# A change to a kernel

A Trainium2 kernel in raw Bass. Each change is traced through the code before it is run; then its result is given, and at the end why.

## The inputs

From the reference program:

~~~python
D_MODEL = 2048
BATCH = 1
SEQ = 512
DEPTH = 1
DEC_BATCH = 8
DEC_SEQ = 4
PAST_LEN = 4096
PAGE_SIZE = 128
HEAD_DIM = 128
N_META = 16
H_ATT = D_MODEL // 256
H_CONV = D_MODEL // 512
H_MLSTM = D_MODEL // 512
D_ATT = H_ATT * HEAD_DIM
D_CONV = H_CONV * HEAD_DIM
D_MLSTM = H_MLSTM * HEAD_DIM
D_MIX = D_ATT + D_CONV + D_MLSTM
CONV_WIDTH = 3
D_FF = 4 * D_MODEL
Q_BLOCK = 128
CHUNK = 128
D_IN = 3 * D_ATT + 3 * D_CONV + 4 * D_MLSTM + 2 * H_MLSTM
ALPHA = (2 * DEPTH) ** 0.25
BETA_INIT = (8 * DEPTH) ** -0.25
SB_SCALE = HEAD_DIM ** -0.5
SB_BIAS_INIT = -6.0
MLSTM_K_SCALE = HEAD_DIM ** -0.5
LN_EPS = 1e-5
RMS_EPS = 1e-6
kernel_name = 'hymba_sb_conv_mlstm_step'
_drawn_inputs = setup_inputs
def setup_inputs(seed: int = 0) -> dict:
    key = jax.random.key(seed)
    ks = jax.random.split(key, 23)
    f32 = jnp.float32
    n_pages = PAST_LEN // PAGE_SIZE
    n_phys = (DEC_BATCH * n_pages * 5) // 4
    def nrm(k, shape, scale=1.0):
        return jax.random.normal(k, shape, f32) * scale
    page_table = jax.random.permutation(ks[4], n_phys)[: DEC_BATCH * n_pages]
    page_table = page_table.reshape(DEC_BATCH, n_pages).astype(jnp.int32)
    return {
        'x_prompt': nrm(ks[0], (BATCH, SEQ, D_MODEL)),
        'x_sample': nrm(ks[1], (DEC_BATCH, DEC_SEQ, D_MODEL)),
        'cache_k': nrm(ks[2], (DEPTH, n_phys, PAGE_SIZE, H_ATT, HEAD_DIM)),
        'cache_v': nrm(ks[3], (DEPTH, n_phys, PAGE_SIZE, H_ATT, HEAD_DIM)),
        'page_table': page_table,
        'state_conv': nrm(ks[5], (DEPTH, DEC_BATCH, CONV_WIDTH - 1, D_CONV)),
        'state_C': nrm(ks[6], (DEPTH, DEC_BATCH, H_MLSTM, HEAD_DIM, HEAD_DIM), 0.1),
        'state_n': nrm(ks[7], (DEPTH, DEC_BATCH, H_MLSTM, HEAD_DIM), 0.1),
        'state_m': nrm(ks[8], (DEPTH, DEC_BATCH, H_MLSTM)),
        'meta_tokens': nrm(ks[9], (N_META, D_MODEL)),
        'w_in': nrm(ks[10], (DEPTH, D_MODEL, D_IN), D_MODEL ** -0.5),
        'sb_bias': SB_BIAS_INIT + nrm(ks[22], (DEPTH, H_ATT), 0.1),
        'conv_w': nrm(ks[11], (DEPTH, CONV_WIDTH, D_CONV), CONV_WIDTH ** -0.5),
        'b_i': nrm(ks[12], (DEPTH, H_MLSTM), 0.1),
        'b_f': 3.0 + nrm(ks[13], (DEPTH, H_MLSTM), 0.5),
        'g_mix': 1.0 + nrm(ks[14], (DEPTH, D_MIX), 0.05),
        'w_out': nrm(ks[15], (DEPTH, D_MIX, D_MODEL), BETA_INIT * D_MIX ** -0.5),
        'ln1_g': 1.0 + nrm(ks[16], (DEPTH, D_MODEL), 0.05),
        'ln1_b': nrm(ks[17], (DEPTH, D_MODEL), 0.02),
        'w_up': nrm(ks[18], (DEPTH, D_MODEL, D_FF), D_MODEL ** -0.5),
        'w_down': nrm(ks[19], (DEPTH, D_FF, D_MODEL), BETA_INIT * D_FF ** -0.5),
        'ln2_g': 1.0 + nrm(ks[20], (DEPTH, D_MODEL), 0.05),
        'ln2_b': nrm(ks[21], (DEPTH, D_MODEL), 0.02),
    }
def setup_inputs(seed=0):
    import zlib
    import numpy as np
    out = dict(_drawn_inputs(seed))
    spreads = {}
    factors = {'ln1_b': 2.687, 'ln2_b': 2.772}
    for name, (base, spread) in spreads.items():
        noise = np.random.default_rng([zlib.crc32(name.encode()), seed]).standard_normal(out[name].shape)
        drawn = base * np.exp(spread * noise) if base else spread * noise
        out[name] = __import__('jax').numpy.asarray(drawn.astype(out[name].dtype))
    for name, factor in factors.items():
        out[name] = (out[name] * factor).astype(out[name].dtype)
    return out
~~~

## The kernel

This version passes the check below. Parts that the changes do not touch are left out, as marked.

~~~python
from contextlib import ExitStack
import concourse.bass as bass
from concourse import mybir
F32 = mybir.dt.float32
F32R = mybir.dt.float32r
I32 = mybir.dt.int32
ALU = mybir.AluOpType
ACT = mybir.ActivationFunctionType
P = 128
D = 2048
KT = D // P
KH = KT // 2
NMETA, SEQ = 16, 512
TP = NMETA + SEQ
NB, NQ = 8, 4
NS = NB * NQ
T = TP + NS
HALF = T // 2
NTT = 5
TAIL = T - 4 * P
# ... lines 21 to 24 left out
HA, HC, HM = 8, 4, 4
HD = 128
NPAGE, PAGE = 32, 128
DFF = 4 * D
SCALE = HD ** -0.5
# ... lines 30 to 34 left out
U_MQ, U_MK, U_MV, U_MO = (3 * HA + 3 * HC + i * HM for i in range(4))
U_GATE = U_MO + HM
COL_GATE = U_GATE * HD
class Chain:
    def __init__(self, eng, sem, base=0):
        self.eng, self.sem, self.base, self.n = eng, sem, base, 0
    def __call__(self, ins):
        self.n += 1
        ins.then_inc(self.sem, 1)
        self.eng.wait_ge(self.sem, self.base + self.n)
# ... lines 45 to 58 left out
NSTEP = 8
# ... lines 60 to 102 left out
def phase_project(nc, dram, keep):
# ... lines 104 to 108 left out
    with ExitStack() as ctx:
        def sb(name, shape, dt=F32):
            return ctx.enter_context(nc.sbuf_tensor("prj_" + name, shape, dt))
        def sem(name):
            keep["prj_sems"].append(nc.alloc_semaphore("prj_" + name))
            return keep["prj_sems"][-1]
# ... lines 115 to 130 left out
        dec8, bias8 = cols[0:NB, 2 * NTT * HM:2 * NTT * HM + HM], cols[:, 2 * NTT * HM + HM:2 * NTT * HM + HM + HA]
# ... lines 132 to 137 left out
        prob, left = sb("prob", [P, 1024]), sb("left", [P, 1025])
# ... lines 139 to 145 left out
        G = ps("G", [P, 4, 512])
        S = ps("S", [P, 2, 512])
        O, X = ps("O", [P, 512]), ps("X", [P, 512])
        BANKS = [G[:, i, :] for i in range(4)] + [S[:, 0, :], S[:, 1, :], O[:, :], X[:, :]]
        x_in = [sem(f"x_in{i}") for i in range(NTT)]
        raw_full = [sem(f"raw_full{i}") for i in range(RAW)]
        stored = [sem(f"stored{i}") for i in range(STAGE)]
        k_in = [sem(f"k_in{i}") for i in range(2)]
        v_in = [sem(f"v_in{i}") for i in range(VR)]
        (x_ps, xh_done, xl_done, scratch_out, hi_done, lo_done, unit0_done, chunk_done, evac_done, consts, small_in, pages_in,
         table_in, kt_done, q_done, qk_done, p_done, dve, a_done, aT_ps, aT_done, av_done, o_copied, oT_ps,
         o_taken, gate_in, gate_dve, gate_act, gate_ps, gate_out, att_in) = (sem(x) for x in (
# ... lines 158 to 160 left out
        v_in += [sem(f"v_last{i}") for i in range(EXTRA)]
# ... lines 162 to 184 left out
        def _(sp):
# ... lines 186 to 217 left out
            def load_heads():
                sp.wait_ge(kt_done, NB * NSTEP)
                sp.dma_start(bias8, every_partition(dram["sb_bias"], HA)).then_inc(att_in, 16)
# ... lines 221 to 261 left out
        def _(po):
            G_ = nc.gpsimd
# ... lines 264 to 273 left out
            for quarter in range(4):
                ins = G_.iota(lane[32 * quarter:32 * (quarter + 1), :], pattern=[[0, NB * NSTEP]], base=0, channel_multiplier=1)
            ins.then_inc(consts, 1)
# ... lines 277 to 280 left out
            G_.tensor_tensor(key_rows[:, :], page_of_row[:, :], lane[:, :], ALU.add).then_inc(consts, 1)
            po.wait_ge(consts, 5)
            with nc.allow_non_contiguous_dma("128 words"):
                bias = dram["sb_bias"]
# ... lines 285 to 321 left out
        def _(pe):
# ... lines 323 to 393 left out
            def turn(b, half):
                pe.wait_ge(a_done, b + 1)
# ... lines 396 to 434 left out
        def _(ac):
# ... lines 436 to 451 left out
            def evac(u):
# ... lines 453 to 464 left out
                if U_MO <= u < U_GATE:
                    ins = A(out, banks, ACT.Sigmoid)
                else:
                    ins = A(out, banks, ACT.Copy, scale=(SCALE if U_MK <= u < U_MV else 1.0))
                ins.then_inc(evac_done, 1)
# ... lines 470 to 473 left out
            def queries(b):
# ... lines 475 to 479 left out
                for quarter in range(4):
                    for db in range(4):
# ... lines 482 to 484 left out
                        ins = A(out, qs[32 * db:32 * (db + 1), :, NQ * b:NQ * (b + 1)].rearrange("p (j g) q -> p j g q", g=2), ACT.Copy)
                ins.then_inc(q_done, 1)
            def probabilities(b, half):
# ... lines 488 to 492 left out
                A(prob[:, 512 * half:512 * (half + 1)].rearrange("p (s i r) -> p s r i", s=4, r=NR),
                  S[:, half, :].rearrange("p (s r i) -> p s r i", s=4, r=NR), ACT.Sigmoid, bias=brow[:, 0:1], scale=SCALE).then_inc(p_done, 1)
# ... lines 495 to 505 left out
            for k in range(-QCHUNK, NSLOT):
# ... lines 507 to 532 left out
                if k == TAIL_SLOT + 3:
# ... lines 534 to 536 left out
                    A(x1, lf, ACT.Ln, bias=1.0).then_inc(gate_act, 1)
# ... lines 538 to 544 left out
        def _(dv):
# ... lines 546 to 569 left out
            def kept(b, half):
# ... lines 571 to 573 left out
            def stick(b):
# ... lines 575 to 581 left out
                V.scalar_tensor_tensor(prob[:, :], prob[:, :], factor[:, 31:32], left[:, 0:1024][:, ::-1], ALU.mult, ALU.mult)\
                    .then_inc(a_done, 1)
            def take_output(b):
                dv.wait_ge(oT_ps, b + 1)
                for g in range(2):
                    src = X[:, g * HD:(g + 1) * HD].rearrange("p (j c) -> p j c", j=NJ)[:, :, NQ * g:NQ * (g + 1)]
                    ins = V.tensor_copy(o_dec[:, g:HA:2, NQ * b:NQ * (b + 1)], src)
                ins.then_inc(o_taken, 1)
# ... lines 590 to 599 left out
            def gates_scanned():
# ... lines 601 to 607 left out
                V.scalar_tensor_tensor(x1[:, 0:1], lf[:, 0:1], 0.0, ig[:, 0:1], ALU.add, ALU.max)
# ... lines 609 to 611 left out
                step(V.tensor_tensor_scan(m_run, f, x1, 0.0, ALU.add, ALU.max))
# ... lines 613 to 616 left out
                for q in range(NQ):
                    ins = V.tensor_tensor(f[:, q:NS:NQ], seg(fade, q), m0, ALU.add)
                ins.then_inc(gate_dve, 1)
# ... lines 620 to 625 left out
            for k in range(-QCHUNK, NSLOT):
# ... lines 627 to 636 left out
                if s == 5 and 0 <= b < NB:
                    kept(b, 0)
# ... lines 639 to 645 left out
def phase_mix(nc, dram, keep, rest):
    ident, ones, o_dec, g_mix, hT = keep["ident"], keep["ones"], keep["o_dec"], keep["g_mix"], keep["hT"]
    w_raw, wh0, wl0 = rest["raw"], rest["wh0"], rest["wl0"]
    prj = dram["prj_scratch"]
    with ExitStack() as ctx:
        def sb(name, shape, dt=F32):
            return ctx.enter_context(nc.sbuf_tensor("mix_" + name, shape, dt))
        def sem(name):
            return ctx.enter_context(nc.semaphore("mix_" + name))
        def ps(name, shape):
            return ctx.enter_context(nc.psum_tensor("mix_" + name, shape, F32))
        att = [[sb(f"att{s}{j}", [P, T]) for j in range(3)] for s in range(2)]
        heads = keep["heads"] + [att[h % 2] for h in range(2, HA)]
        cnv = [[sb(f"cnv{s}{j}", [P, T]) for j in range(3)] for s in range(2)]
        mls = [[sb(f"mls{s}{j}", [P, T]) for j in range(4)] for s in range(2)]
# ... lines 661 to 667 stand in the diff
        own = sb("own", [P, NS])
        not_prompt = keep["not_prompt"]
        unseen, unseen_tail = sb("unseen", [P, P], F32R), sb("unseen_tail", [TAIL, TAIL], F32R)
        mask_le, mask_tail_le = sb("mask_le", [P, P]), sb("mask_tail_le", [TAIL, TAIL])
        tn = sb("tn", [TAIL, HA])
        cols = sb("cols", [P, 2 * NTT * HM + HM + HA])
        b_col, e_col = (cols[:, i * NTT * HM:(i + 1) * NTT * HM].rearrange("p (t m) -> p t m", t=NTT) for i in range(2))
        dec8, bias8 = cols[0:NB, 2 * NTT * HM:2 * NTT * HM + HM], cols[:, 2 * NTT * HM + HM:2 * NTT * HM + HM + HA]
        gap_col, bias_not = sb("gap_col", [TAIL, 1]), sb("bias_not", [P, HA])
# ... lines 677 to 692 left out
        w_all = [shared[:, i * sum(wide):(i + 1) * sum(wide)] for i in range(2)]
        ws_all = shared[:, 2 * sum(wide):3 * sum(wide)]
# ... lines 695 to 697 left out
        kn = [kvn[i][:, 1, :, :] for i in range(2)]
        hn, vwp = kvn[0][:, 0, :, :], kvn[1][:, 0, :, :]
# ... lines 700 to 708 left out
        G = [ps(f"G{i}", [P, 2, 512]) for i in range(2)]
        B4, B5, B6, B7 = (ps(f"B{i}", [P, 512]) for i in range(4, 8))
        S45 = [B4, B5]
        AT = [G[0][:, i, :] for i in range(2)]
        KV = [G[1][:, i, :] for i in range(2)]
        N = [G[0][:, t // 3, t % 3 * (HD + 1):(t % 3 + 1) * (HD + 1)] for t in range(NTT)]
        H4 = G[0][:, 1, 2 * (HD + 1):2 * (HD + 1) + TAIL]
        SCORE = [B4[:, 0:512], B6[:, 0:wide[1]], B4[:, 0:wide[2]], B5[:, 0:wide[3]], B5[:, 64:64 + TAIL]]
        att_in = [sem(f"att_in{i}") for i in range(2)]
        cnv_in = [sem(f"cnv_in{i}") for i in range(2)]
        c0_in = [sem(f"c0_in{i}") for i in range(2)]
        kv_out = [sem(f"kv_out{i}") for i in range(2)]
        mls_in = [sem(f"mls_in{i}") for i in range(2)]
        (small_in, state_in, consts, w_in, state_ps, state_taken, cols_taken, rows_in, kvT_done, kv_act, s_done, p_done, a_done,
# ... lines 723 to 734 stand in the diff
        nc.clear_and_free_semaphores(keep["prj_sems"])
        block = ctx.enter_context(nc.Block(no_gpsimd_drain=True))
        HALVES = [slice(0, HALF_M), slice(HALF_M, TM)]
        ORDER = (4, 3, 2, 1, 0)
        ML_ORDER = (0, 4, 1, 2, 3)
        ITEMS = NTT * HA
# ... lines 741 to 786 left out
        def _(pe):
            mm, tr = nc.tensor.matmul, nc.tensor.transpose
            def turn_states():
                pe.wait_ge(state_in, 32)
                for c in range(HC):
                    tr(B7[:, 128 + c * 2 * NB:128 + (c + 1) * 2 * NB], cstate[:, c * P:(c + 1) * P], ident[0:2 * NB, 0:2 * NB])
                for m in range(HM):
                    last = tr(B7[:, 192 + m * NB:192 + (m + 1) * NB], n0nat[:, m, :], ident[0:NB, 0:NB])
                last.then_inc(state_ps, 1)
            def natural(v_T, k_T, v_bank, k_bank, tails):
# ... lines 797 to 802 left out
                last.then_inc(kvT_done, 1)
            def scores(i):
# ... lines 805 to 807 left out
                if n == 0:
# ... lines 809 to 812 left out
                    mm(S45[0][0:TAIL, 0:4 * P], q_T[:, 4 * P:T], k_T[:, 0:4 * P], start=True, stop=True)
                    mm(S45[1][0:TAIL, 0:TAIL], q_T[:, 4 * P:T], k_T[:, 4 * P:T], start=True, stop=False)
                    if i == 0:
                        pe.wait_ge(unseen_done, 1)
                    last = mm(S45[1][0:TAIL, 0:TAIL], ident_r[0:TAIL, 0:TAIL], unseen_tail[:, :], start=False, stop=True)
                else:
                    pe.wait_ge(p_done, i if n < 3 else i - 1)
                    w = (t + 1) * P
                    bank = S45[(t + 1) % 2]
                    if t > 0:
                        mm(bank[:, 0:w - P], q_T[:, t * P:w], k_T[:, 0:w - P], start=True, stop=True)
                    mm(bank[:, w - P:w], q_T[:, t * P:w], k_T[:, w - P:w], start=True, stop=False)
                    last = mm(bank[:, w - P:w], ident_r[:, :], unseen[:, :], start=False, stop=True)
                last.then_inc(s_done, 1)
            def turn(i):
# ... lines 828 to 830 left out
                pe.wait_ge(a_done, i + 1)
                if i >= 2:
                    pe.wait_ge(aT_done, i - 1)
                if n == 0:
                    pe.wait_ge(kv_act, h + 1)
                    mm(B6[:, 320:320 + NS], along_row(tn[0:TAIL, h:h + 1], P), ident[0:TAIL, NMETA:TAIL], start=True, stop=True)
                for k in range(t + 1):
                    kr = TT[k][1]
                    last = tr(AT[i % 2][0:kr, k * r:(k + 1) * r], attn[i % 3][0:r, k * P:k * P + kr], ident[0:r, 0:r])
                last.then_inc(aT_ps, 1)
            def weigh(i):
                h, n = divmod(i, NTT)
                t = ORDER[n]
                r = TT[t][1]
# ... lines 845 to 850 stand in the diff
                    pe.wait_ge(state_taken, 1)
                out = B6[:, 256:256 + TAIL] if t == 4 else B7[:, t * P:(t + 1) * P]
                for k in range(t + 1):
                    kr = TT[k][1]
                    aT = attnT4[0:kr, k, :] if t == 4 else attnT[n % 2][0:kr, k, :]
                    last = mm(out, kvn[h % 2][0:kr, 0, k, :], aT, start=(k == 0), stop=(k == t))
                last.then_inc(o_ps, 1)
            for i in range(ITEMS + 3):
                h, n = divmod(i, NTT)
                if i < ITEMS:
# ... lines 861 to 863 left out
                if 0 <= i - 2 < ITEMS:
                    turn(i - 2)
                if i < ITEMS and n == 0:
# ... lines 867 to 869 left out
                    natural(v_T, k_T, KV[0], KV[1], B6)
                if i >= 3:
                    weigh(i - 3)
            pe.wait_ge(o_free, HA)
            pe.wait_ge(tail_done, HA)
            def begin(m):
# ... lines 876 to 879 left out
                natural(v_T, k_T, KV[0], KV[1], B6)
# ... lines 881 to 888 left out
            def turn_state(m):
                pe.wait_ge(c0_in[m % 2], 16 * (m // 2 + 1))
                for b in range(NB):
                    last = tr(KV[b // 4][:, b % 4 * P:(b % 4 + 1) * P], c0[m % 2][:, b, :], ident[:, :])
# ... lines 893 to 979 left out
            for h in range(KT):
                if h >= len(SPREAD):
                    pe.wait_ge(norm_done, h - len(SPREAD) + 1)
# ... lines 983 to 988 left out
        def _(ac):
            A = nc.scalar.activation
            step = Chain(ac, act)
            def sigmoid(i):
# ... lines 993 to 997 left out
                if i >= 2:
                    ac.wait_ge(a_done, i - 1)
                if i >= 3:
                    ac.wait_ge(aT_ps, i - 2)
                seen, kept = prob[i % 2][0:r, :], attn[i % 3][0:r, :]
                if t == 4:
# ... lines 1004 to 1015 stand in the diff
                t = ORDER[n]
                r = TT[t][1]
                bank = AT[i % 2]
                ac.wait_ge(aT_ps, i + 1)
                if t == 4:
                    if h > 0:
                        ac.wait_ge(o_ps, NTT * (h - 1) + 1)
                    A(attnT4[:, 0:4, :], bank[:, 0:4 * r].rearrange("p (k r) -> p k r", k=4), ACT.Copy)
                    A(attnT4[0:r, 4, :], bank[0:r, 4 * r:5 * r], ACT.Copy).then_inc(aT_done, 1)
                else:
                    if i >= 3:
                        ac.wait_ge(o_ps, i - 1 if n >= 3 else i - 2)
                    A(attnT[n % 2][:, 0:t + 1, :], bank[:, 0:(t + 1) * P].rearrange("p (k r) -> p k r", k=t + 1),
# ... lines 1029 to 1031 left out
            A(unseen[:, :], keep["mask_lt"], ACT.Copy).then_inc(unseen_done, 1)
            ac.wait_ge(cols_taken, 1)
            for i in range(ITEMS + 3):
                h, n = divmod(i, NTT)
                if i < ITEMS:
                    sigmoid(i)
                if 0 <= i - 2 < ITEMS:
                    copy_aT(i - 2)
                if i < ITEMS and n == 0:
                    ac.wait_ge(kvT_done, h + 1)
                    if h >= 2:
                        ac.wait_ge(kv_out[h % 2], 96 * (h // 2))
# ... lines 1044 to 1056 stand in the diff
                A(sq[h % len(sq)], hT[:, h, NMETA:T], ACT.Square).then_inc(sq_done, 1)
            def exponentials(m, places):
                for n in places:
                    k = ML_ORDER[n]
                    x = w[m % 2][k][0:TT[k][1], :]
                    ac.wait_ge(e_arg, NTT * m + n + 1)
                    A(x, x, ACT.Exp).then_inc(e_done, 1)
            for m in range(HM):
                v, k_nat, wm = vn[m % 2], kn[m % 2], w[m % 2]
                ac.wait_ge(kvT_done, HA + m + 1)
                if m >= 2:
                    ac.wait_ge(cs_ps, m - 1)
                else:
                    ac.wait_ge(kv_out[m], 96 * HA // 2)
                A(v[:, 0:4, 0:HD], KV[0][:, :].rearrange("p (t d) -> p t d", t=4), ACT.Copy)
                A(v[0:TAIL, 4, 0:HD], B6[0:TAIL, 0:HD], ACT.Copy)
                A(k_nat[:, 0:4, :], KV[1][:, :].rearrange("p (t d) -> p t d", t=4), ACT.Copy)
# ... lines 1074 to 1080 left out
                if m == 2:
                    ac.wait_ge(w_in, 32)
                    A(wh0[:, :, :], w_raw[:, 0, :, :], ACT.Copy).then_inc(w_hi0, 1)
# ... lines 1084 to 1092 left out
                for n in range(2):
                    ins = A(c0T[:, 4 * n:4 * n + 4, 0:HD], KV[n].rearrange("p (b v) -> p b v", b=4), ACT.Copy)
                ins.then_inc(c0_copied, 1)
# ... lines 1096 to 1100 left out
                else:
                    ac.wait_ge(kv_out[1], 96 * HA // 2)
                for k in range(NTT):
                    kr = NMETA if k == 4 else P
                    last_col = TP - 1 - TT[k][0]
                    A(vwp[0:kr, k, :], v[0:kr, k, 0:HD], ACT.Copy, scale=wm[k][0:kr, last_col:last_col + 1])
                for b in range(NB):
                    col = NMETA + NQ * b + NQ - 1
                    ins = A(vws[:, b, :], v[0:TAIL, 4, 0:HD], ACT.Copy, scale=wm[4][0:TAIL, col:col + 1])
                ins.then_inc(vw_done, 1)
# ... lines 1111 to 1122 left out
                for t, (t0, r) in enumerate(TT):
                    ins = A(hn[0:r, t, :], N[t][0:r, 0:HD], ACT.Copy, scale=inv[0:r, t:t + 1])
                ins.then_inc(hn_done, 1)
# ... lines 1126 to 1128 left out
            for c in range(2):
                A(sd[c], G[1][:, c, 0:HALF_M], ACT.Sqrt, scale=1.0 / HD, bias=eps[:, 0:1]).then_inc(sd_done, 1)
# ... lines 1131 to 1135 left out
        def _(dv):
            V = nc.vector
            step = Chain(dv, dve)
            step(V.tensor_copy(cols[:, :], keep["cols"]))
            V.tensor_scalar(bias_not[:, :], bias8, -1.0, None, ALU.mult)
            step(V.tensor_copy(gap_col[:, :], not_prompt))
            step(V.tensor_scalar(bias_tail[:, :], bias8[0:TAIL, :], gap_col[:, :], None, ALU.add))
            V.tensor_scalar(bias_tail_not[:, :], bias_tail[:, :], -1.0, None, ALU.mult).then_inc(cols_taken, 1)
            V.memset(qsc[:, :, :], 0.0)
# ... lines 1145 to 1169 stand in the diff
                    V.tensor_copy(n0T[:, :, :], B7[:, 192:192 + HM * NB].rearrange("p (m b) -> p m b", m=HM)).then_inc(state_taken, 1)
                if n == 3 and h < HA:
                    dv.wait_ge(o_ps, NTT * h + 1)
                    step(V.tensor_tensor(own[:, :], o_dec[:, h, :], B6[:, 320:320 + NS], ALU.mult))
                    V.tensor_copy(hT[:, h, 512:TP], B6[:, 256:256 + NMETA])
                    V.tensor_tensor(hT[:, h, TP:T], own[:, :], B6[:, 256 + NMETA:256 + TAIL], ALU.add).then_inc(tail_done, 1)
            us = sext[:, :].rearrange("p (b j) -> p b j", b=NB)
            step(V.memset(uext[:, 0:2], 0.0))
            def convolve(c):
# ... lines 1179 to 1187 left out
                for j in range(3):
# ... lines 1189 to 1192 left out
                    else:
                        V.scalar_tensor_tensor(y[:, 0:TP], uext[:, j:j + TP], tap, y[:, 0:TP], ALU.mult, ALU.add)
                        step(V.scalar_tensor_tensor(ys, us[:, :, j:j + NQ], tap, ys, ALU.mult, ALU.add))
                V.tensor_tensor(hT[:, HA + c, :], bc[:, :], y[:, :], ALU.mult).then_inc(conv_done, 1)
            def arguments(m, places):
                for n in places:
# ... lines 1199 to 1201 left out
                    V.tensor_scalar(w[m % 2][k][0:kr, :], m_row[0:kr, m, k0:end], b_col[0:kr, k, m:m + 1], 0.0, ALU.add, ALU.min)\
                        .then_inc(e_arg, 1)
            def weights(m, n):
# ... lines 1205 to 1213 left out
                if k == 0:
                    V.tensor_tensor(out[:, 0:512], wk[:, 0:512], SCORE[0], ALU.mult)
                    ins = V.tensor_tensor(out[:, 512:TP], wk[:, 512:TP], B5[:, 0:NMETA], ALU.mult)
                else:
                    ins = V.tensor_tensor(out[0:kr, :], wk[0:kr, :], SCORE[k][0:kr, :], ALU.mult)
                ins.then_inc(w_done, 1)
# ... lines 1220 to 1237 left out
            def gate_head(m):
# ... lines 1239 to 1241 left out
                V.tensor_tensor(hT[:, HA + HC + m, 512:T], H4, o_T[:, 512:T], ALU.mult).then_inc(h_done, 1)
# ... lines 1243 to 1249 left out
            def update_samples(m):
                dv.wait_ge(cs_ps, m + 1)
                state = c0[m % 2]
                for b in range(NB):
                    last = NQ * b + NQ - 1
                    ins = V.scalar_tensor_tensor(state[:, b, :], state[:, b, :], sbc[:, m, last:last + 1],
                                                 G[0][:, b // 4, b % 4 * P:(b % 4 + 1) * P], ALU.mult, ALU.add)
                ins.then_inc(head_done, 1)
# ... lines 1258 to 1260 left out
            for m in range(HM):
                if m == 0:
                    dv.wait_ge(aT_ps, ITEMS - 1)
# ... lines 1264 to 1280 left out
            dv.wait_ge(w_hi0, 1)
# ... lines 1282 to 1289 left out
            for h in range(KT):
                x = hT[:, h, NMETA:NMETA + HALF_M]
                dv.wait_ge(bc_ps, h + 1)
                V.scalar_tensor_tensor(x, x, g_mix[:, h:h + 1], SPREAD[h % len(SPREAD)][:, 0:HALF_M], ALU.mult, ALU.mult)\
                    .then_inc(norm_done, 1)
# ... lines 1295 to 1297 left out
        def _(po):
            G_ = nc.gpsimd
# ... lines 1300 to 1315 left out
                po.dma_start(g_mix[:, :], dram["g_mix"][0].rearrange("(k p) -> p k", p=P)).then_inc(small_in, 16)
                for c in range(HC):
                    po.dma_start(convw[:, c, :], dram["conv_w"][0, :, c * P:(c + 1) * P].rearrange("j p -> p j"))\
                        .then_inc(small_in, 16)
            G_.memset(eps[:, :], RMS_EPS).then_inc(consts, 1)
            G_.memset(pick[:, :], 0.0).then_inc(consts, 1)
            po.wait_ge(consts, 4)
# ... lines 1323 to 1328 stand in the diff
                    po.dma_start(prompt[0:512, h, :].rearrange("(t p) d -> p t d", p=P), src[:, n, 0:4, :]).then_inc(kv_out[h % 2], 16)
                    po.dma_start(prompt[512:TP, h, :], src[0:NMETA, n, 4, :]).then_inc(kv_out[h % 2], 16)
                    po.dma_start(sample[:, :, h, :].rearrange("b q d -> (b q) d"), src[NMETA:TAIL, n, 4, :]).then_inc(kv_out[h % 2], 16)
            for m in range(HM):
                if m == HM - 1:
                    po.wait_ge(cout_done, 1)
                    po.dma_start(dram["conv_prompt"][0, 0], cout[0:2, :]).then_inc(m_out, 16)
# ... lines 1336 to 1342 left out
            for i in range(2):
                po.wait_ge(kv_out[i], 96 * HA // 2)
def cell(x, k, c):
    return x[:, 2 * (k // KH) + c, k % KH, :]
def twice(bank):
    return bass.AP(bank.tensor, bank.offset, [bank.ap[0], [0, 2], bank.ap[1]])
# ... lines 1349 to 1359 left out
def phase_out(nc, dram, keep, big):
    ones, hT = keep["ones"], big["y"]
    xh, xl, raw, ring_h, ring_l = (big[x] for x in ("xh", "xl", "raw", "ring_h", "ring_l"))
    y = hT
    with ExitStack() as ctx:
        def sb(name, shape, dt=F32):
            return ctx.enter_context(nc.sbuf_tensor("out_" + name, shape, dt))
# ... lines 1367 to 1371 left out
        HALF_K = [slice(0, KH), slice(KH, KT)]
        def sem(name):
            return ctx.enter_context(nc.semaphore("out_" + name))
# ... lines 1375 to 1383 left out
        G = big["G"]
        R, SQ = G[3], G[2]
        SPREAD = [x[:, i, 0:HALF_M] for x in (R, SQ) for i in range(2)]
        raw_full = [sem(f"raw_full{i}") for i in range(2)]
        xr_in = [sem(f"xr_in{i}") for i in range(2)]
        (hi_done, lo_done, unit_done, y_done, consts, small_in,
         hh_done, hl_done, total_done, shift_done, c_done, c2_done, c2_ps, sd1_done,
         x1_done, acc_done, stat_done, sub_done, mul_done, bc_ps, norm_done, dve) = (sem(x) for x in (
# ... lines 1392 to 1426 left out
        def _(po):
            G_ = nc.gpsimd
            G_.memset(eps[:, 1:2], LN_EPS).then_inc(consts, 1)
            for c, cols in enumerate(HALVES):
                for n in range(KT - 1):
# ... lines 1432 to 1434 left out
                    if n == 0:
                        ins = G_.tensor_copy(total[:, cols], y[:, 0, cols])
                    else:
                        po.wait_ge(total_done, (KT - 1) * c + n)
                        ins = G_.tensor_tensor(total[:, cols], total[:, cols], y[:, n, cols], ALU.add)
                    ins.then_inc(total_done, 1)
        @block.tensor
        def _(pe):
# ... lines 1443 to 1457 left out
            def spread(h):
                if h >= len(SPREAD):
                    pe.wait_ge(norm_done, h - len(SPREAD) + 1)
# ... lines 1461 to 1463 left out
            def early_mean(c):
                if c == 0:
                    pe.wait_ge(norm_done, KT)
# ... lines 1467 to 1514 left out
        def _(ac):
# ... lines 1516 to 1522 left out
            def split(n):
                for i in range(2):
                    split_part(n, i)
            def high(h, c):
                A(cell(xh, h, c), hT[:, h, HALVES[c]], ACT.Copy).then_inc(hh_done, 1)
# ... lines 1528 to 1534 left out
            def deviation(c):
                ac.wait_ge(stat_done, 4 * c + 5)
                A(rs[:, HALVES[c]], rs[:, HALVES[c]], ACT.Sqrt, bias=eps[:, 1:2]).then_inc(sd1_done, 1)
            def scale(k, c):
                x = y[:, k, HALVES[c]]
                ac.wait_ge(mul_done, KT * c + k + 1)
                A(x, x, ACT.Identity, scale=vecs[:, 0, k:k + 1], bias=vecs[:, 1, k:k + 1]).then_inc(x1_done, 1)
# ... lines 1542 to 1551 left out
            for j in range(NPASS - 1):
                split(j + 2)
                c, u = divmod(j, KT)
                for h in second_half(j):
                    ac.wait_ge(norm_done, h + 1)
# ... lines 1557 to 1585 left out
        def _(dv):
# ... lines 1587 to 1592 left out
            def split(n):
                for i in range(2):
                    split_part(n, i)
            def low(n, k, c):
                dv.wait_ge(hh_done, n + 1)
                V.tensor_tensor(cell(xl, k, c), hT[:, k, HALVES[c]], cell(xh, k, c).bitcast(F32), ALU.subtract).then_inc(hl_done, 1)
            def residual(j):
# ... lines 1600 to 1604 left out
                V.scalar_tensor_tensor(out, xr[j % 2][:, 1, :], ALPHA, out, ALU.mult, ALU.add).then_inc(y_done, 1)
            def from_centre(n, c):
# ... lines 1607 to 1610 left out
                V.tensor_tensor(out[:, HALVES[c]], y[:, n, HALVES[c]], centre[:, HALVES[c]], ALU.add).then_inc(c_done, 1)
            def accumulate(n, c):
                dv.wait_ge(c2_done, KT * c + n + 1)
                if n > 0:
                    dv.wait_ge(acc_done, (KT - 1) * c + n)
                    V.tensor_tensor(squares[:, HALVES[c]], squares[:, HALVES[c]], sq[n % 4][:, HALVES[c]], ALU.add).then_inc(acc_done, 1)
# ... lines 1617 to 1633 left out
            def subtract_mean(k, c):
                x = y[:, k, HALVES[c]]
                V.tensor_tensor(x, x, shift[:, HALVES[c]], ALU.add).then_inc(sub_done, 1)
# ... lines 1637 to 1645 left out
            for j in range(NPASS - 1):
# ... lines 1647 to 1660 left out
                for h in second_half(j):
                    x = hT[:, h, HALVES[1]]
                    dv.wait_ge(bc_ps, h + 1)
                    V.scalar_tensor_tensor(x, x, g_mix[:, h:h + 1], SPREAD[h % len(SPREAD)], ALU.mult, ALU.mult).then_inc(norm_done, 1)
# ... lines 1665 to 1704 left out
def phase_ff(nc, dram, keep, big):
# ... lines 1706 to 1716 left out
    W = HALF_M
    Q = [raw[i // 2][:, KH * (i % 2):KH * (i % 2) + KH, :] for i in range(4)]
    all_raw = keep["raw"][:, :, :, :].rearrange("p a k n -> p (a k n)")
    with ExitStack() as ctx:
        def sem(name):
            return ctx.enter_context(nc.semaphore("ff_" + name))
# ... lines 1723 to 1743 left out
        COMBOS = 7
        PLACE = (6, 3, 4, 2, 0, 1, 5)
        made = [base[:, KT * T - 4 * W:KT * T + 4 * W], over("made1", [P, 8 * W], U_AT)[:, :]]
        split = [[base[:, (2 * i + j) * COMBOS * W:(2 * i + j + 1) * COMBOS * W] for j in range(2)] for i in range(2)]
# ... lines 1748 to 1761 left out
        X = [[G[2 * i + d // 2][:, d % 2, :] for d in range(DOWN)] for i in range(2)]
# ... lines 1763 to 1772 left out
        raw_full = [sem(f"raw_full{i}") for i in range(4)]
        five_full = [sem(f"five_full{i}") for i in range(7)]
        spilled = [sem(f"spilled{i}") for i in range(2)]
        win_in = [sem(f"win_in{i}") for i in range(COMBOS)]
        y_in = [sem(f"y_in{i}") for i in range(2)]
        (hi_done, lo_done, up_done, sum_done, copied, added, relu_done, positive, uh_done, low_done, down_ps, y_done, turned,
         sums_made, combo_hi, combo_lo, y_out, small_in, sample_ps, end_act, end_dve, end_pool, dve, stored) = (
            sem(x) for x in ("hi_done lo_done up_done sum_done copied added relu_done positive uh_done low_done down_ps y_done turned "
# ... lines 1781 to 1838 left out
        def _(sp):
# ... lines 1840 to 1860 left out
            def spill(b):
# ... lines 1862 to 1864 left out
                for j in range(2):
                    sp.dma_start(dram["u_scratch"][chunk, j, :, :, k, :].rearrange("c p t -> p c t"),
                                 split[i][j].rearrange("p (c t) -> p c t", c=COMBOS)).then_inc(spilled[i], 16)
# ... lines 1868 to 1982 left out
        def _(pe):
# ... lines 1984 to 2063 left out
            def down_last(base):
# ... lines 2065 to 2067 left out
                for t in range(NT):
                    if t >= 2:
                        pe.wait_ge(end_dve, DVE_AT[f"centre {t - 2}"])
                    for d in range(DOWN):
                        if t == 0:
                            pe.wait_ge(lo_done, base + d + 1)
                        if t == 1 and d == 3:
                            pe.wait_ge(end_dve, DVE_AT["scale s"])
                        w_hi, w_lo = (flat(x).rearrange("p (k n) -> p k n", k=FB) for x in slots[d])
                        bank = X[t % 2][d]
# ... lines 2078 to 2098 left out
        def _(ac):
# ... lines 2100 to 2143 left out
            def copy(out, bank, g, n):
                ac.wait_ge(up_done, product_at(g, n))
                A(out, bank, ACT.Copy).then_inc(copied, 1)
# ... lines 2147 to 2158 left out
            def combos_high(b):
# ... lines 2160 to 2165 left out
                A(split[i][0].bitcast(F32R), combos(b), ACT.Copy).then_inc(combo_hi, 1)
# ... lines 2167 to 2201 left out
            A(ident_a, ident[:, :], ACT.Copy, scale=ALPHA).then_inc(end_act, 1)
            ac.wait_ge(end_pool, POOL_AT["part_sum"])
            some = part_sum[:, 64:96]
            A(select.rearrange("p (a n) -> p a n", a=4), bass.AP(some.tensor, some.offset, [some.ap[0], [0, 4], some.ap[1]]),
              ACT.Copy, scale=0.25).then_inc(end_act, 1)
            ac.wait_ge(sample_ps, PE_AT["rows"])
            A(rows, SAMPLE, ACT.Copy).then_inc(end_act, 1)
            def deviation(t):
                ac.wait_ge(end_dve, DVE_AT[f"moments {t}"])
                s = 4 * (t % 2)
                A(mv[:, s + 2:s + 3], mv[:, s + 1:s + 2], ACT.Sqrt, bias=eps).then_inc(end_act, 1)
            ac.wait_ge(sample_ps, PE_AT["var"])
            A(mv_s[:, 4:5], MEAN[:, 1:2], ACT.Sqrt, bias=eps).then_inc(end_act, 1)
            deviation(0)
            ac.wait_ge(end_dve, DVE_AT["scale s"])
            A(out_s, rows, ACT.Identity, scale=mv_s[:, 4:5], bias=mv_s[:, 5:6]).then_inc(end_act, 1)
# ... lines 2218 to 2220 left out
        def _(dv):
# ... lines 2222 to 2227 left out
            def add_first(t):
                dv.wait_ge(down_ps, t + 1)
                out = two(y[:, first_tile(t), :])
                V.scalar_tensor_tensor(out, G[2 + t % 2][:, :, 0:HALF_M], 1.0 / ALPHA, out, ALU.mult, ALU.add).then_inc(y_done, 1)
            def combine(out, in0, in1, op):
                V.tensor_tensor(out, in0, in1, op).then_inc(sum_done, 1)
            def accumulate(out, in1):
                V.tensor_tensor(out, out, in1, ALU.add).then_inc(added, 1)
# ... lines 2236 to 2319 left out
            for g in range(NUP):
# ... lines 2321 to 2336 left out
                V.tensor_tensor(split[half_of(b - 1)][1].bitcast(F32R), combos(b - 1), split[half_of(b - 1)][0], ALU.subtract).then_inc(combo_lo, 1)
# ... lines 2338 to 2343 left out
            def to_y(out, src):
                V.scalar_tensor_tensor(out, src, 1.0 / ALPHA, out, ALU.mult, ALU.add).then_inc(y_done, 1)
# ... lines 2346 to 2350 left out
            for v in range(NVISIT):
                g = NUP + v
                p, banks = v % NPAIR, banks_of(g)
                left, right = 2 * p, 2 * p + 1
# ... lines 2355 to 2392 left out
            def statistics(t, banks):
                for d in banks:
                    dv.wait_ge(down_ps, KT + DOWN * t + d + 1)
                    ins = V.bn_stats(stats[:, d, :], X[t % 2][d])
# ... lines 2397 to 2400 left out
            def centre(t):
                s = 4 * (t % 2)
                dv.wait_ge(end_dve, DVE_AT[f"moments {t}"])
                for i in range(2):
                    last = V.scalar_tensor_tensor(
# ... lines 2406 to 2412 left out
            def shift(t):
# ... lines 2414 to 2416 left out
                V.scalar_tensor_tensor(out[t], out[t], mv[:, s + 2:s + 3], offset, ALU.mult, ALU.add).then_inc(end_dve, 1)
# ... lines 2418 to 2425 left out
            V.scalar_tensor_tensor(mv_s[:, 3:4], mv_s[:, 2:3], mv_s[:, 2:3], mv_s[:, 1:2], ALU.mult, ALU.add).then_inc(end_dve, 1)
# ... lines 2427 to 2455 left out
        def _(po):
            G_ = nc.gpsimd
# ... lines 2458 to 2478 left out
def phase_mlp(nc, dram, keep):
    with ExitStack() as ctx:
# ... lines 2481 to 2487 left out
        for n in ("xh", "xl"):
            big[n] = ctx.enter_context(nc.sbuf_tensor("big_" + n, [P, 4, KH, HALF_M], F32R))
        big["G"] = [ctx.enter_context(nc.psum_tensor(f"big_G{i}", [P, 2, 512], F32)) for i in range(4)]
# ... lines 2491 to 2500 left out
def program(nc, dram):
    with ExitStack() as ctx:
        def sb(name, shape, dt=F32):
            return ctx.enter_context(nc.sbuf_tensor(name, shape, dt))
        base = sb("base", [P, KT * T + 2 * TM])
        small = base[:, KT * T:KT * T + 2 * TM]
        hT = base[:, 0:KT * T].rearrange("p (k t) -> p k t", k=KT)
# ... lines 2508 to 2550 left out
~~~

## The check

Each version is built for the chip and then run in the instruction-level simulator with its race detector on. The run must end, and the outputs must be finite and agree with the reference within bounds. A version can fail by a data race, a semaphore race, a deadlock, NaN or inf, wrong values, a read of memory that it has not written, or a refusal by the build. The simulator fills memory that was never written with NaN and refuses most reads of bytes that still belong to an earlier tile.

## Change 1, to the kernel above

~~~diff
--- before.py
+++ after.py
@@ -661,7 +661,7 @@
         kvn = [sb(f"kvn{i}", [P, 2, NTT, HD]) for i in range(2)]
         shared = sb("shared", [P, 6 * T + 1 + 8 * P])
         prob = [shared[:, i * T:(i + 1) * T] for i in range(2)]
-        left = shared[:, 3 * T:4 * T + 1]
+        left = [shared[:, 3 * T:4 * T + 1], sb("left1", [P, T + 1])[:, :]]
         attn = [shared[:, (4 + i) * T + 1:(5 + i) * T + 1] for i in range(2)] + [shared[:, 2 * T:3 * T]]
         attnT = [shared[:, 6 * T + 1 + 4 * P * i:6 * T + 1 + 4 * P * (i + 1)].rearrange("p (k n) -> p k n", k=4) for i in range(2)]
         attnT4 = sb("attnT4", [P, NTT, TAIL])
@@ -723,12 +723,12 @@
          aT_ps, aT_done, o_ps, o_free, tail_done, dve, act, pool, cnew_ps, cout_done, conv_done,
          c0_ps, c0_copied, sml_ps, w_done, qsc_done, num_ps, den_done, hn_done, h_ps, h_done, vw_done,
          cp_ps, cs_ps, head_done, e_arg, e_done, m_out, sq_done, sq_ps, sd_done, rs_done, bc_ps,
-         norm_done, w_hi0, unseen_done) = (sem(x) for x in (
+         norm_done, w_hi0, unseen_done, kv_dve) = (sem(x) for x in (
              "small_in state_in consts w_in state_ps state_taken cols_taken rows_in kvT_done kv_act s_done p_done a_done "
              "aT_ps aT_done o_ps o_free tail_done dve act pool cnew_ps cout_done conv_done "
              "c0_ps c0_copied sml_ps w_done qsc_done num_ps den_done hn_done h_ps h_done vw_done "
              "cp_ps cs_ps head_done e_arg e_done m_out sq_done sq_ps sd_done rs_done bc_ps "
-             "norm_done w_hi0 unseen_done").split())
+             "norm_done w_hi0 unseen_done kv_dve").split())
         SPREAD = (G[1][:, 0, :], G[1][:, 1, :], B5, B6)
         SQ_ORDER = (*range(11), 12, 13, 14, 11, 15)
         GROUP_AT = [max(SQ_ORDER.index(h) for h in range(4 * i, 4 * i + 4)) + 1 for i in range(KT // 4)]
@@ -845,6 +845,7 @@
                 pe.wait_ge(aT_done, i + 1)
                 if n == 0:
                     pe.wait_ge(kv_act, h + 1)
+                    pe.wait_ge(kv_dve, h + 1)
                 if n == 1 and h > 0:
                     pe.wait_ge(o_free, h)
                 elif n == 1:
@@ -1004,12 +1005,12 @@
                     bias, bias_off = bias_tail[:, h:h + 1], bias_tail_not[:, h:h + 1]
                     A(seen[:, 4 * P:T], S45[1][0:r, 0:TAIL], ACT.Sigmoid, bias=bias8[0:r, h:h + 1], scale=SCALE)
                     A(seen[:, 0:4 * P], S45[0][0:r, 0:4 * P], ACT.Sigmoid, bias=bias, scale=SCALE)
+                    A(kept[:, 4 * P:T], S45[1][0:r, 0:TAIL], ACT.Sigmoid, bias=bias_not[0:r, h:h + 1], scale=-SCALE)
                     ins = A(kept[:, 0:4 * P], S45[0][0:r, 0:4 * P], ACT.Sigmoid, bias=bias_off, scale=-SCALE)
                 else:
                     bank = S45[(t + 1) % 2]
-                    ins = A(seen[:, 0:w], bank[0:r, 0:w], ACT.Sigmoid, bias=bias8[0:r, h:h + 1], scale=SCALE)
-                    if w > P:
-                        ins = A(kept[:, 0:w - P], bank[0:r, 0:w - P], ACT.Sigmoid, bias=bias_not[0:r, h:h + 1], scale=-SCALE)
+                    A(seen[:, 0:w], bank[0:r, 0:w], ACT.Sigmoid, bias=bias8[0:r, h:h + 1], scale=SCALE)
+                    ins = A(kept[:, 0:w], bank[0:r, 0:w], ACT.Sigmoid, bias=bias_not[0:r, h:h + 1], scale=-SCALE)
                 ins.then_inc(p_done, 1)
             def copy_aT(i):
                 h, n = divmod(i, NTT)
@@ -1044,13 +1045,7 @@
                         ac.wait_ge(o_ps, NTT * (h - 1))
                     out = kvn[h % 2]
                     A(out[:, 1, 0:4, :], KV[1][:, :].rearrange("p (t d) -> p t d", t=4), ACT.Copy)
-                    A(out[:, 0, 0:4, :], KV[0][:, :].rearrange("p (t d) -> p t d", t=4), ACT.Copy)
                     A(out[0:TAIL, :, 4, :], B6[0:TAIL, 0:2 * HD].rearrange("p (n d) -> p n d", n=2), ACT.Copy).then_inc(kv_act, 1)
-                if n == 3 and h > 0:
-                    ac.wait_ge(o_ps, NTT * h)
-                    A(hT[:, h - 1, 0:512], B7[:, :], ACT.Copy).then_inc(o_free, 1)
-            ac.wait_ge(o_ps, NTT * HA)
-            A(hT[:, HA - 1, 0:512], B7[:, :], ACT.Copy).then_inc(o_free, 1)
             def square(h):
                 if h >= len(sq):
                     ac.wait_ge(sq_ps, 1)
@@ -1145,25 +1140,35 @@
             V.memset(dens[:, :], 1.0)
             for i in range(2):
                 V.memset(vn[i][:, :, HD:HD + 1], 1.0)
-            step(V.memset(left[:, 0:1], 1.0))
+            V.memset(left[0][:, 0:1], 1.0)
+            step(V.memset(left[1][:, 0:1], 1.0))
             def stick(i):
                 h, n = divmod(i, NTT)
                 t = ORDER[n]
                 r = TT[t][1]
                 w = T if t == 4 else (t + 1) * P
-                p, a = prob[i % 2][0:r, :], attn[i % 3][0:r, :]
+                p, a, rest_of = prob[i % 2][0:r, :], attn[i % 3][0:r, :], left[i % 2][0:r, :]
                 dv.wait_ge(p_done, i + 1)
-                own_keys = slice(4 * P, T) if t == 4 else slice(w - P, w)
-                step(V.tensor_scalar(a[:, own_keys], p[:, own_keys], -1.0, 1.0, ALU.mult, ALU.add))
+                if i >= 2:
+                    dv.wait_ge(a_done, i - 1)
                 newest_first = a[:, 0:w][:, ::-1]
-                step(V.tensor_tensor_scan(left[0:r, 1:w + 1], newest_first, newest_first, 1.0, ALU.mult, ALU.bypass))
+                step(V.tensor_tensor_scan(rest_of[:, 1:w + 1], newest_first, newest_first, 1.0, ALU.mult, ALU.bypass))
                 if t == 4:
-                    V.tensor_copy(tn[:, h:h + 1], left[0:r, T:T + 1])
-                V.tensor_tensor(a[:, 0:w], p[:, 0:w], left[0:r, 0:w][:, ::-1], ALU.mult).then_inc(a_done, 1)
+                    V.tensor_copy(tn[:, h:h + 1], rest_of[:, T:T + 1])
+                V.tensor_tensor(a[:, 0:w], p[:, 0:w], rest_of[:, 0:w][:, ::-1], ALU.mult).then_inc(a_done, 1)
             for i in range(ITEMS + 4):
                 h, n = divmod(i, NTT)
                 if i < ITEMS:
                     stick(i)
+                if i < ITEMS and n == 0:
+                    dv.wait_ge(kvT_done, h + 1)
+                    if h >= 2:
+                        dv.wait_ge(kv_out[h % 2], 96 * (h // 2))
+                        dv.wait_ge(o_ps, NTT * (h - 1))
+                    V.tensor_copy(kvn[h % 2][:, 0, 0:4, :], KV[0][:, :].rearrange("p (t d) -> p t d", t=4)).then_inc(kv_dve, 1)
+                if n == 3 and h > 0:
+                    dv.wait_ge(o_ps, NTT * h)
+                    V.tensor_copy(hT[:, h - 1, 0:512], B7[:, :]).then_inc(o_free, 1)
                 if i == 0:
                     dv.wait_ge(state_ps, 1)
                     V.tensor_copy(csT[:, :, :], B7[:, 128:128 + HC * 2 * NB].rearrange("p (c n) -> p c n", c=HC))
@@ -1323,6 +1328,7 @@
             G_.memset(pick[:, 31:32], 1.0).then_inc(consts, 1)
             for h in range(HA):
                 po.wait_ge(kv_act, h + 1)
+                po.wait_ge(kv_dve, h + 1)
                 for n, name in ((1, "k"), (0, "v")):
                     prompt, sample = dram[name + "_prompt"][0, 0], dram[name + "_sample"][0]
                     src = kvn[h % 2]
~~~

### Trace

1. The diff, hunk by hunk.
- Hunk 1: `left` becomes a pair, `shared[:, 3*T:4*T+1]` and a new SBUF tensor `left1` [P, T+1].
- Hunk 2: new semaphore `kv_dve`.
- Hunk 3: PE `weigh` with n == 0 also waits `kv_dve >= h+1`.
- Hunk 4: ScalarE `sigmoid` writes `kept` (`attn[i % 3]`) over the own-key columns too, reading `S45`.
- Hunk 5: ScalarE loses the copy `KV[0]` → `kvn[h%2][:, 0, 0:4, :]`, the `B7` → `hT` copies, and their `o_ps` waits.
- Hunk 6: VectorE memsets both `left`, drops `step(tensor_scalar)`, waits `a_done >= i-1`, uses `left[i % 2]`, and takes over the `KV[0]` copy (`kv_dve`) and the `B7` copy (`o_free`).
- Hunk 7: GpSimd waits `kv_dve >= h+1` before the k/v stores.

2. Constants: T = 528 + 32 = 560, TAIL = 48, ITEMS = 40. `left1` adds 561 × 4 = 2244 bytes per partition; the phase total cannot be formed from the printed lines.

3. Values of hunk 4. The removed line gave 1 − p. The new line gives sigmoid(−SCALE·s − bias), with `bias_not` = −`bias8`, which equals 1 − sigmoid(SCALE·s + bias). For t == 4, `seen[:, 4P:T]` uses `bias8`, so `bias_not[0:r]` is the matching negation. Masked entries carry `unseen` in the same bank, so both forms see the same argument. `bias_not` is written before `cols_taken`, which ScalarE waits for. `ac.wait_ge(aT_ps, i - 2)` precedes the write of `attn[i % 3]`, so `turn(i-3)` has read it. The values match.

4. `left` between items. Scan(i) writes `left[i%2][:, 1:w+1]`, last read by the `tensor_tensor` of `stick(i-2)`, whose increment makes `a_done` = i−1. At i = 2 the wait is 1, at i = 39 it is 38. Column 0 of both is memset, and `step` on the second memset waits. The scan's read of `a` follows `p_done >= i+1`, attached to the last activation. The scan is under `step` before `tn` and the multiply read it. Closed by `dv.wait_ge(a_done, i - 1)`.

5. `o_free`. VectorE copies at n == 3, h > 0: i = 8, 13, …, 38, and i = 43 (h = 8, n = 3), inside `range(ITEMS + 4)`. That is 8 increments, matching `pe.wait_ge(o_free, HA)`. Copy at i = 8 waits `o_ps >= 5`, which is `weigh(4)`, issued at PE iteration 7. The next write of `B7` is `weigh(6)` (h = 1, n = 1), which waits `o_free >= 1`. `stick(8)` needs `scores(8)`, issued at iteration 8, before `weigh(6)` at iteration 9. No cycle and no overlap on `B7`.

6. Deadlock on `kv_dve`. At i = 5h VectorE waits `kvT_done >= h+1`. PE issues `natural` at iteration 5h after `turn(5h-2)`, which needs `a_done >= 5h-1`, already given by `stick(5h-2)`. `weigh(5h)` at iteration 5h+3 then finds `kv_dve`. For h = 2, `kv_out[0] >= 96` needs only head 0's stores, gated on `kv_act` and `kv_dve` = 1. Every wait can be met.

7. Bank sharing at the new copy. `natural(v_T, k_T, KV[0], KV[1], B6)` fills `KV[0]` = `G[1][:, 0, :]` and `KV[1]` = `G[1][:, 1, :]`, 2 KiB each, so two banks. VectorE reads `KV[0]` while ScalarE reads `KV[1]` and `B6`. The Trainium skill, "PSUM — Partial Sum Buffer", forbids two engines on one bank and quadrant; these are different banks.

8. Does the next `natural` overwrite `KV[0]` before VectorE has read it? `natural` for head h+1 comes at iteration 5h+5, after `weigh(5h)` at iteration 5h+3 waited `kv_dve >= h+1`. For h = 7, `weigh(35)` precedes `begin(0)`. Closed by hunk 3.

9. Write-after-read on `kvn[h%2][:, 0, 0:4]`. Head h−2 read it in `weigh(5(h-2))` … `weigh(5(h-2)+4)`, which ends at `o_ps` = 5(h−1), the value waited for; its stores are covered by `kv_out >= 96*(h//2)` (6 DMAs × 16). ScalarE writes `out[0:TAIL, :, 4, :]`, tile 4 only, disjoint bytes.

10. Waits lost with hunk 5. ScalarE had `wait_ge(o_ps, NTT*h)` at n == 3 and a final `wait_ge(o_ps, 40)`. The first was needed for `B7`; `copy_aT` keeps its own `o_ps` waits for `attnT`. After the loop, ScalarE's last `copy_aT(39)` waits `o_ps >= 38`. Then m = 0 waits `kvT_done >= 9`, from `begin(0)`, which PE issues after `o_free >= 8`; that increment follows `o_ps >= 40`. So `o_ps >= 40` still reaches ScalarE through PE. `kn[m]` writes keep `kv_out[m] >= 384`.

11. New writer of `hT`'s columns 0:512. `square(h)` reads `hT[:, h, NMETA:T]` on ScalarE; columns 0:512 were written by ScalarE and are now written by VectorE. Columns 512:T were already VectorE's, under `tail_done`. Every ScalarE instruction after `kvT_done >= 9` is ordered behind `o_free >= 8` and `tail_done >= 8` through PE's waits before `begin`. The calls of `square` are left out; its definition stands after the attention loop and, after the definition of `exponentials`, the next printed code is the m loop.

12. `B7` in the first trips. `turn_states` writes `B7[:, 128:224]`; VectorE reads it at i = 0 after `state_ps`, now behind `kvT_done >= 1`. `weigh(1)` waits `state_taken`. `natural` for h = 0 sits at iteration 0, needing nothing from `state_taken`; the call site of `turn_states` is left out. No cycle shows.

13. `B6` at n == 3. VectorE's tail reads of `B6[:, 320:352]` and `B6[:, 256:304]` at i = 5h+3 now come after the `B7` copy, slightly later. Writers: `turn(5h)` and `weigh(5h)` before, under `o_ps >= 5h+1`; `natural(h+1)` at iteration 5h+5 after `turn(5h+3)`, which waits `a_done >= 5h+4`, raised before the tail reads. Any `tail_done` wait there is in left-out lines and unchanged by the diff. ScalarE's read of `B6[0:TAIL, 0:256]` precedes via `kv_act` → `weigh(5h)` → `o_ps`.

14. `tn`. The copy reads the stepped scan and precedes the multiply carrying `a_done`. It overwrites a fresh column h. Scan(5h+2) rewrites `left[i%2]` only to column 3P = 384 (t = 2), below T = 560; a later t == 4 scan on the same buffer, i = 5h+10, waits `a_done >= 5h+9`. Ordered.

15. Reuse of `shared` by `w_all`: VectorE waits `aT_ps >= ITEMS-1` at m = 0, unchanged; `left[1]` leaves `shared`, so aliasing does not grow. Stale uses of `left` in left-out lines are not visible.

16. Weighing. No race, cycle or wrong value follows from the printed lines. The riskiest new access is VectorE's read of `KV[0]` against the next `natural`, closed by `pe.wait_ge(kv_dve, h + 1)`. The remaining risks are the 2244 added bytes of SBUF and the cross-engine read of `hT` in `square`. The forecast is a pass.

Verdict before the run: it passes the check (chance of passing: 72 in 100).

### Result

The version passed the check. It also gave the right result on a Trainium2 chip.

## Why change 1 passed

A near version failed with a data race:

~~~text
RaceCondition: Single-core race (core 0)
WRITE(mix_shared) without proper synchronization with prior op READ(mix_shared) which is DVE instruction #324, but this WRITE is only synchronized with DVE instructions through #322.
Prior Instruction I-16559 : DVE TensorTensor out=[dt.float32@mix_shared_set+2241:[[4385, 48], [1, 560]]] in=[dt.float32@mix_shared_set:[[4385, 48], [1, 560]], dt.float32@mix_shared_set+2239:[[4385, 48], [-1, 560]]] op=AluOpType.mult  update:S[mix_a_done]++1
[cut]
~~~

From that version to this one:

~~~diff
--- before.py
+++ after.py
@@ -662,5 +662,5 @@
         shared = sb("shared", [P, 6 * T + 1 + 8 * P])
         prob = [shared[:, i * T:(i + 1) * T] for i in range(2)]
-        left = shared[:, 3 * T:4 * T + 1]
+        left = [shared[:, 3 * T:4 * T + 1], sb("left1", [P, T + 1])[:, :]]
         attn = [shared[:, (4 + i) * T + 1:(5 + i) * T + 1] for i in range(2)] + [shared[:, 2 * T:3 * T]]
         attnT = [shared[:, 6 * T + 1 + 4 * P * i:6 * T + 1 + 4 * P * (i + 1)].rearrange("p (k n) -> p k n", k=4) for i in range(2)]
@@ -1141,5 +1141,6 @@
             for i in range(2):
                 V.memset(vn[i][:, :, HD:HD + 1], 1.0)
-            step(V.memset(left[:, 0:1], 1.0))
+            V.memset(left[0][:, 0:1], 1.0)
+            step(V.memset(left[1][:, 0:1], 1.0))
             def stick(i):
                 h, n = divmod(i, NTT)
@@ -1147,11 +1148,13 @@
                 r = TT[t][1]
                 w = T if t == 4 else (t + 1) * P
-                p, a = prob[i % 2][0:r, :], attn[i % 3][0:r, :]
+                p, a, rest_of = prob[i % 2][0:r, :], attn[i % 3][0:r, :], left[i % 2][0:r, :]
                 dv.wait_ge(p_done, i + 1)
+                if i >= 2:
+                    dv.wait_ge(a_done, i - 1)
                 newest_first = a[:, 0:w][:, ::-1]
-                step(V.tensor_tensor_scan(left[0:r, 1:w + 1], newest_first, newest_first, 1.0, ALU.mult, ALU.bypass))
+                step(V.tensor_tensor_scan(rest_of[:, 1:w + 1], newest_first, newest_first, 1.0, ALU.mult, ALU.bypass))
                 if t == 4:
-                    V.tensor_copy(tn[:, h:h + 1], left[0:r, T:T + 1])
-                V.tensor_tensor(a[:, 0:w], p[:, 0:w], left[0:r, 0:w][:, ::-1], ALU.mult).then_inc(a_done, 1)
+                    V.tensor_copy(tn[:, h:h + 1], rest_of[:, T:T + 1])
+                V.tensor_tensor(a[:, 0:w], p[:, 0:w], rest_of[:, 0:w][:, ::-1], ALU.mult).then_inc(a_done, 1)
             for i in range(ITEMS + 4):
                 h, n = divmod(i, NTT)
~~~

The weakest place was `left`. The kernel had one `left`: scan(i+1) rewrites it, and the multiply of `stick(i)` reads it. In the passing kernel `step(V.tensor_scalar(a[:, own_keys], ...))` stood between the two and waited for its own completion, which placed the scan after that multiply. The change removes that line.

The near version kept one `left` and added no wait. Its message names the earlier read, I-16559. The output is at `mix_shared_set+2241` = 4·560+1, which is `attn[0]`. The reversed input starts at +2239 = 3·560+559, which is `left[0:r, 0:560][:, ::-1]` with 48 rows, carrying `a_done`. So it is the multiply of a t == 4 item. The write is cut from the message; the printed lines fix it as the next item's scan into `left[0:r, 1:w + 1]`. The multiply is DVE instruction #324, and the write is synchronized only through #322, the stepped scan of the same item, with the `tn` copy between them. The other input, `prob[0]` at offset 0, is next written by ScalarE behind `ac.wait_ge(a_done, i - 1)`, which covers this multiply.

The rule comes from the message: a VectorE write over bytes that an earlier VectorE instruction reads needs, between the two, a wait that covers that reader's completion or an explicit drain. The Trainium skill, "VectorE: DVE Perf Modes", measures the read-after-write case only.

This version alternates `left[i % 2]`, and `dv.wait_ge(a_done, i - 1)` waits for the multiply of `stick(i-2)`, the last reader of that buffer. `step` on the second memset covers column 0 of both. The near version on a chip: not run.

The trace in hindsight. The forecast was right. Step 4 decided it, closing the reuse of `left[i % 2]` with `dv.wait_ge(a_done, i - 1)`. It never said that the removed `step(V.tensor_scalar(...))` had guarded the single `left`, and step 16 ranked the `KV[0]` read as riskiest instead.

Step 10 is right in "last `copy_aT(39)` waits `o_ps >= 38`": `ORDER[4]` = 0 and n = 4, so `i - 1` = 38 holds on recount. 

Steps 2, 11, 12, 13 and 15 rested on left-out lines: the SBUF total, the `square` calls, the `turn_states` call, a `tail_done` wait and other uses of `left`. The pass settles the 2244 added bytes and the `hT` read in `square`.

To carry over. When a change removes a waited instruction (`step(...)`) from a VectorE loop, list the buffers that one trip reads and the next rewrites, and check that a wait that covers the reader's completion or an explicit drain, or a second buffer with such a wait, still orders them.
